# A change to a kernel

A Trainium2 kernel in raw Bass. Each change is traced through the code before it is run; then its result is given, and at the end why.

## The inputs

From the reference program:

~~~python
D_MODEL = 1024
BATCH = 1
SEQ = 256
DEPTH = 1
D_MIX = D_MODEL
CONV_WIDTH = D_MIX // 2
CONV_GROUPS = 8
CONV_K = 3
DN_WIDTH = D_MIX - CONV_WIDTH
DN_HEADS = 4
DN_HEAD_DIM = DN_WIDTH // DN_HEADS
DN_CONV_K = 4
DN_CHUNK = 64
IN_COLS = 3 * CONV_WIDTH + 4 * DN_WIDTH + 2 * DN_HEADS
MEM_LEN = 256
X_HEADS = 4
X_HEAD_DIM = D_MODEL // X_HEADS
PEER_HEADS = 8
PEER_KEYS = 128
PEER_EXPERTS = PEER_KEYS * PEER_KEYS
PEER_TOPK = 16
PEER_QDIM = 128
PEER_HALF = PEER_QDIM // 2
PEER_BLOCK = 128
EPS = 1e-6
DEPTH_2 = 2
GRID_W = 64
CTX_LEN = 256
N_MIXERS = 4
MIX_CONV = 0
MIX_POOL = 1
MIX_MLA = 2
MIX_CHUNK = 3
BRANCH = D_MODEL
CONV_WIDTH_2 = 31
POOL_WINDOWS = (2, 4, 8, 16)
POOL_GROUP = BRANCH // len(POOL_WINDOWS)
MLA_HEADS = D_MODEL // 128
MLA_NOPE = 128
MLA_ROPE = 64
MLA_V = 128
MLA_Q_RANK = 3 * D_MODEL // 8
MLA_KV_RANK = D_MODEL // 4
MLA_KVC = MLA_KV_RANK + MLA_ROPE
MLA_SCALE = (MLA_NOPE + MLA_ROPE) ** -0.5
ROPE_THETA = 10000.0
Q_BLOCK = 128
CHUNK = 128
def setup_inputs(seed=0):
    out = dict(first_inputs(seed))
    for name, value in second_inputs(seed + 1).items():
        if name != "x":
            out[name + "_2"] = value
    return out
def setup_inputs(seed=0):
    import zlib
    import numpy as np
    out = dict(_drawn_inputs(seed))
    spreads = {}
    factors = {'dn_norm': 5.277,
     'norm_x': 8.0,
     'norm_mem': 8.0,
     'norm_ffn': 15.006,
     'norm_final': 2.884,
     'norm_g_2': 3.661,
     'b_mod_2': 6.945,
     'cv_db_2': 8.0,
     'cv_ln_g_2': 7.356,
     'cv_ln_b_2': 33.805,
     'pl_scale_2': 6.447}
    for name, (base, spread) in spreads.items():
        noise = np.random.default_rng([zlib.crc32(name.encode()), seed]).standard_normal(out[name].shape)
        drawn = base * np.exp(spread * noise) if base else spread * noise
        out[name] = jnp.asarray(drawn.astype(out[name].dtype))
    for name, factor in factors.items():
        out[name] = (out[name] * factor).astype(out[name].dtype)
    return out
~~~

## The kernel

This version passes the check below. Parts that the changes do not touch are left out, as marked.

~~~python
from contextlib import ExitStack
import concourse.bass as bass
from concourse import mybir
F32 = mybir.dt.float32
U32 = mybir.dt.uint32
ALU = mybir.AluOpType
ACT = mybir.ActivationFunctionType
AX_X = mybir.AxisListType.X
P = 128
D = 1024
S = 256
KB = D // P
TT = S // P
# ... lines 14 to 21 left out
for _name, _w in (("norm_mix", 8), ("norm_x", 8), ("norm_mem", 8), ("norm_ffn", 8), ("norm_final", 8),
                  ("norm_g0", 8), ("norm_g1", 8), ("conv_w", TAPS * 4), ("dn_conv_w", DN_TAPS * 12),
                  ("dn_norm", 1), ("cv_dw", CV_TAPS * 8), ("cv_db", 8), ("ln_g", 8), ("ln_b", 8),
# ... lines 25 to 30 left out
for _name, _w in (("ones", P), ("eps", 1), ("one", 1), ("iota16", 16), ("ident", P), ("upto", P), ("whole", P),
# ... lines 32 to 37 left out
UNITS = (["q", "k", "v", "b", "c", "h", "z"] + ["mem_k0", "mem_k1", "mem_v0", "mem_v1"]
         + ["mix_out0", "mix_out1", "xq0", "xq1", "xo0", "xo1", "pq0", "pq1"]
         + [f"cv_ab{i}" for i in range(4)] + ["cv_g0", "cv_g1", "cv_out0", "cv_out1"]
         + ["pl_v0", "pl_v1", "pl_g0", "pl_g1", "grp", "pl_out0", "pl_out1"])
CHAIN_UNITS = [["q", "k", "v", "b", "c", "h", "z", "mem_k0", "mem_k1", "mem_v0", "mix_out0", "mix_out1", "xq0", "xq1", "mem_v1",
                "xo0", "xo1", "pq0", "pq1"],
               ["q", "k", "v", "b", "c", "h", "z", "mix_out0", "mix_out1", "xq0", "xq1", "xo0", "xo1", "pq0", "pq1"]]
LAST_UNITS = UNITS[UNITS.index("cv_ab0"):]
LOADS = [(t, u) for t in range(TT) for u in CHAIN_UNITS[t]] + [(2, u) for u in LAST_UNITS]
W_SLOTS = 3
PQ1_SLOT = 3
LOAD_SLOT = ([i % 3 for i in range(len(CHAIN_UNITS[0]) - 1)] + [PQ1_SLOT] + [1 - i % 2 for i in range(len(CHAIN_UNITS[1]))]
             + [i % 3 for i in range(len(LAST_UNITS))])
LOAD_NO = {tu: i for i, tu in enumerate(LOADS)}
LOAD_COUNT = [LOAD_SLOT[:i + 1].count(LOAD_SLOT[i]) for i in range(len(LOADS))]
PAIR_BANKS = 2
# ... lines 54 to 60 stand in the diff
    FIRST_LAST[_u] = _n
    _n += LAST_PAIRS[_u]
FILL_FROM = 9
FILLS = [{}, {}]
for _i, _n in enumerate([f"{u}{g}" for u in ("c", "h", "z") for g in range(4)]
                        + [f"{u}{h}{g}" for u in ("mem_k0", "mem_k1", "mem_v0") for h in "ab" for g in range(4)]):
    FILLS[0].setdefault(FILL_FROM + _i // 2, []).append((_n[:-1], int(_n[-1])))
for _i, _n in enumerate([f"mem_v1{h}{g}" for h in "ab" for g in range(4)]):
    FILLS[0].setdefault(35 + _i // 2, []).append((_n[:-1], int(_n[-1])))
for _i, _n in enumerate([f"{u}{g}" for u in ("c", "h", "z") for g in range(4)]):
    FILLS[1].setdefault(FILL_FROM - 1 + _i, []).append((_n[:-1], int(_n[-1])))
FILLED = [{s + 1: [u for u, g in f if g == 3] for s, f in FILLS[t].items()} for t in range(TT)]
# ... lines 73 to 77 left out
TILE_BANKS = 3
CHAIN_TILES = (["ss_q", "ss_k", "gcum", "gB", "ktok", "vtok", "KK", "QK", "NT"]
               + ["P2", "PT2", "TT2", "P4", "PT4", "TT4", "P8", "TT8", "Y32", "T16", "T32", "TT32", "Y64", "TT64"]
               + ["intraT", "u", "wT"])
TILES = []
for _t in range(TT):
    TILES += ["ss_x.0", "logits.0", "ss_mem.0", "ss_x.1"] if _t == 0 else ["logits.1"]
    TILES += [f"{n}.{_t}" for n in CHAIN_TILES]
    for _c in (2 * _t, 2 * _t + 1):
# ... lines 87 to 93 stand in the diff
ROUNDS = 2 * GROUPS
GATHERS = ROUNDS * TOPK
RING = 8
BATCH = 2
SLOTS = GATHERS // BATCH
PER_GROUP = 2 * TOPK // BATCH
PER_TILE = SLOTS // TT
AUX = ["rep0.0", "rep0.1"]
for _q in range(GROUPS):
# ... lines 103 to 119 left out
H3_PARTS = (slice(0, P), slice(P, S - G), slice(S - G, S))
EARLY = 2
def build(nc, x_t, mem_t, cols_d, c_d, const_d, small_d, keys_d, units_d, grp_d, mod_d, uv_d, out_d, dbg=None):
    with ExitStack() as ctx:
        def sb(name, shape, dt=F32):
            return ctx.enter_context(nc.sbuf_tensor(name, shape, dt))
        sems = {}
        def sem(name):
            if name not in sems:
                sems[name] = ctx.enter_context(nc.semaphore(name))
            return sems[name]
        hA = sb("hA", [P, KB, S])
        xn = sb("xn", [P, KB, S])
        rinv = sb("rinv", [P, 1, S])
        wring = sb("wring", [P, W_SLOTS, KB, 512])
# ... lines 135 to 137 left out
        modc = sb("modc", [P, 48])
        gmod = sb("gmod", [P, 2, KB])
# ... lines 140 to 149 left out
        ps = ctx.enter_context(nc.psum_tensor("ps", [P, 8, 512], F32))
        def col(name, i=0, n=1):
            return cols[:, COLS[name][0] + i:COLS[name][0] + i + n]
        def cst(name):
            return const[:, CONST[name][0]:CONST[name][0] + CONST[name][1]]
        ident, ones = cst("ident"), cst("ones")
        def area(first, n):
            return arena[:, first:first + n]
        def blocks(ap, b):
            return ap.rearrange("p (b t) -> p b t", b=b)
# ... lines 160 to 166 left out
        def tokens(t):
            return slice(t * P, (t + 1) * P)
# ... lines 169 to 182 left out
        pq = blocks(area(R + 4096, 1024), KB)
        keys = blocks(area(R + 5120, 1024), PH)
        M = R + 13 * 512
        qkv = blocks(area(M, 1536), 12)
        sq = blocks(area(M, 1024), KB)
        zT, oT = blocks(area(M, 512), 4), blocks(area(M + 1024, 512), 4)
        qkv_pad = area(M + 1536, 12 * 131).rearrange("p (b t) -> p b t", b=12)
        yT = blocks(area(M + 1536, 1024), KB)
        hc_pad = area(M + 2560, 4 * 130).rearrange("p (b t) -> p b t", b=4)
        M2 = M + 1536 + 12 * 131
        bT = blocks(area(M2, 512), 4)
        S_st = blocks(area(M2 + 512, 512), NH)
        norm2 = area(M2 + 1024, 1024)
        cT, o_norm = blocks(norm2[:, 0:512], 4), norm2[:, 512:1024]
# ... lines 197 to 199 left out
        M3 = M2 + 2048
        mem_kT = blocks(area(M3, 2048), KB)
# ... lines 202 to 221 left out
        hB = blocks(area(12288, 2048), KB)
        ypad = area(0, 8 * 286).rearrange("p (b t) -> p b t", b=KB)
        sgb = blocks(area(2304, 512), 2)
        odd_taps = area(2816, S)
        tap_diag = [area(a, CV_TAPS * P).rearrange("p (a c) -> p a c", a=CV_TAPS) for a in (M4, 14336)]
        yc, gT, ycn = (blocks(area(5120 + 2048 * i, 2048), KB) for i in range(3))
        vpad = area(14336, 8 * 272).rearrange("p (b t) -> p b t", b=KB)
        win = [area(16512 + 544 * i, 544).rearrange("p (b t) -> p b t", b=2) for i in range(4)]
# ... lines 230 to 235 stand in the diff
            counts[name] = counts.get(name, 0) + 1
            ins.then_inc(sem(name), 1)
            return counts[name]
        def signal(eng, name, n=1):
            counts[name] = counts.get(name, 0) + n
            eng.sem_inc(sem(name), n)
        def did(eng, ins, name):
            n = post(ins, name)
            eng.wait_ge(sem(name), n)
            return n
        def need(eng, name, n=1):
            eng.wait_ge(sem(name), n)
        def tile_bank(name):
            return 4 + TILE_NO[name] % TILE_BANKS
        def tile_ps(name):
            return ps[:, tile_bank(name), :]
        def tile_heads(name):
            return blocks(tile_ps(name), NH)
        def tile_ready(eng, name):
            eng.wait_ge(sem("tiles"), TILE_NO[name] + 1)
        def tile_used(ins, name):
            ins.then_inc(sem(f"tile_free{tile_bank(name)}"), 1)
        def tile_used_wait(eng, ins, name):
            tile_used(ins, name)
            eng.wait_ge(sem(f"tile_free{tile_bank(name)}"), TILE_NO[name] // TILE_BANKS + 1)
        def pair_ps(t, name):
            return ps[:, PAIR_NO[t, name] % PAIR_BANKS, :]
        def pair_ready(eng, t, name):
            eng.wait_ge(sem("pairs"), PAIR_NO[t, name] + 1)
        def pair_used_wait(eng, ins, t, name):
            n = PAIR_NO[t, name]
            ins.then_inc(sem(f"pair_free{n % PAIR_BANKS}"), 1)
            eng.wait_ge(sem(f"pair_free{n % PAIR_BANKS}"), n // PAIR_BANKS + 1)
        def last_ps(p):
            return ps[:, p % LAST_BANKS, :]
        def last_ready(eng, p):
            eng.wait_ge(sem("last_pairs"), p + 1)
        def last_used_wait(eng, ins, p):
            ins.then_inc(sem(f"last_free{p % LAST_BANKS}"), 1)
            eng.wait_ge(sem(f"last_free{p % LAST_BANKS}"), p // LAST_BANKS + 1)
        aux_ps = ps[:, 2, :]
        def aux_ready(eng, name):
            eng.wait_ge(sem("aux"), AUX_NO[name] + 1)
        def aux_used_wait(eng, ins, name):
            ins.then_inc(sem("aux_free"), 1)
            eng.wait_ge(sem("aux_free"), AUX_NO[name] + 1)
        def acc_ps(q):
            return ps[:, 7 if q % 2 else 3, 0:256]
        block = ctx.enter_context(nc.Block())
        @block.sync
        def _(sp):
            sp.dma_start(hA[:, :, tokens(0)], x_t[:, :, tokens(0)]).then_inc(sem("x_in0"), 16)
            sp.dma_start(cols[:], cols_d).then_inc(sem("cols_in"), 16)
            for n, (t, u) in enumerate(LOADS):
# ... lines 290 to 293 left out
                if (t, u) == (2, "cv_ab2"):
                    sp.wait_ge(sem("chain_done"), TT)
                    sp.wait_ge(sem("row_free6"), GATHERS // RING)
                    sp.wait_ge(sem("row_free7"), GATHERS // RING)
                elif before and before[-1][0] == 2:
                    sp.wait_ge(sem("last_pairs"), FIRST_LAST[before[-1][1]] + LAST_PAIRS[before[-1][1]])
                elif slot == PQ1_SLOT:
                    sp.wait_ge(sem("pairs"), PAIR_NO[t, "xo1"] + 1)
                elif before:
                    b, v = before[-1]
                    sp.wait_ge(sem("pairs"), PAIR_NO[b, v + "b" if v.startswith("mem") else v] + 1)
                if u == "cv_g0":
                    sp.dma_start(count_inv, const_d[:, NCONST_KEPT:]).then_inc(sem("count_in"), 16)
                if u == "grp":
                    sp.dma_start(wring[:, slot, 0:4, :].rearrange("p k n -> p (k n)"), grp_d).then_inc(sem(f"w_in{slot}"), 16)
                else:
                    a = UNITS.index(u)
                    sp.dma_start(weights(t, u).rearrange("p k n -> p (k n)"),
                                 units_d[a if a < UNITS.index("grp") else a - 1]).then_inc(sem(f"w_in{slot}"), 16)
                if n == 0:
                    sp.dma_start(mem_n, mem_t).then_inc(sem("mem_in"), 16)
                if n == 2:
                    sp.dma_start(hA[:, :, tokens(1)], x_t[:, :, tokens(1)]).then_inc(sem("x_in1"), 16)
            for i in range(4):
                need(sp, "result", 2 * (i + 1))
                sp.dma_start(out_d[:, 2 * i:2 * i + 2], hB[:, 2 * i:2 * i + 2]).then_inc(sem("stored"), 16)
# ... lines 320 to 336 left out
        def _(pe):
            def tile_begin(name):
                n = TILE_NO[name]
                if n >= TILE_BANKS:
                    pe.wait_ge(sem(f"tile_free{tile_bank(name)}"), n // TILE_BANKS)
                return tile_ps(name)
            def sum_channels(name, src, width, ready=None):
                out = tile_begin(name)
                for k in range(KB):
                    if ready:
                        ready(k)
                    mm = pe.matmul(out[:, 0:width], lhsT=ones, rhs=src[:, k, :], start=(k == 0), stop=(k == KB - 1))
                post(mm, "tiles")
            def pair_begin(t, name, first_half):
                n = PAIR_NO[t, name]
                if first_half:
                    load = LOAD_NO[t, name.rstrip("ab") if name.startswith("mem") else name]
                    pe.wait_ge(sem(f"w_in{LOAD_SLOT[load]}"), 16 * LOAD_COUNT[load])
# ... lines 355 to 372 left out
            def quarter(t, name, g):
# ... lines 374 to 376 left out
                half = "ab".index(name[-1]) if memory else 0
# ... lines 378 to 402 left out
                post(mm, "tiles")
# ... lines 404 to 474 left out
                post(mm, "tiles")
# ... lines 476 to 483 left out
                        post(pe.matmul(out, lhsT=ones, rhs=norm2[:, 512 * i:512 * (i + 1)], start=True, stop=True), "tiles")
# ... lines 485 to 559 left out
                        post(mm, "tiles")
# ... lines 561 to 569 left out
                    post(mm, "tiles")
# ... lines 571 to 574 left out
                        post(mm, "tiles")
# ... lines 576 to 578 left out
                post(pe.matmul(out, lhsT=ones, rhs=o_norm, start=True, stop=True), "tiles")
# ... lines 580 to 601 left out
                    post(mm, "tiles")
# ... lines 603 to 609 left out
                    post(mm, "tiles")
# ... lines 611 to 622 left out
                    post(mm, "tiles")
# ... lines 624 to 640 left out
                        post(mm, "tiles")
# ... lines 642 to 670 left out
            post(pe.matmul(aux_ps[:, 0:2 * G], lhsT=ones, rhs=last_sums.rearrange("p i n -> p (i n)"), start=True, stop=True), "aux")
            def first_half():
                load = LOAD_NO[2, "cv_ab0"]
                w = wring[:, LOAD_SLOT[load]]
                pe.wait_ge(sem(f"w_in{LOAD_SLOT[load]}"), 16 * LOAD_COUNT[load])
                p = FIRST_LAST["cv_ab0"]
                out = last_ps(p)
                for t in range(TT):
# ... lines 679 to 681 left out
                    for j in range(2):
                        for k in range(KB):
                            mm = pe.matmul(out[:, j * S + t * P:j * S + (t + 1) * P], lhsT=w[:, k, j * P:(j + 1) * P],
                                           rhs=xn[:, k, tokens(t)], start=(k == 0), stop=(k == KB - 1))
                post(mm, "last_pairs")
            def last_half(u, i, rhs, ready=None, between=None):
                load = LOAD_NO[2, u]
                w = wring[:, LOAD_SLOT[load]]
                p = FIRST_LAST[u] + i
                if i == 0:
                    pe.wait_ge(sem(f"w_in{LOAD_SLOT[load]}"), 16 * LOAD_COUNT[load])
                if p >= LAST_BANKS:
                    pe.wait_ge(sem(f"last_free{p % LAST_BANKS}"), p // LAST_BANKS)
                out = last_ps(p)
                for j in range(2):
                    if j and between:
                        between()
                    for k in range(KB):
                        if ready and i == 0 and j == 0:
                            ready(k)
                        mm = pe.matmul(out[:, j * S:(j + 1) * S], lhsT=w[:, k, (2 * i + j) * P:(2 * i + j + 1) * P],
                                       rhs=rhs[:, k, :], start=(k == 0), stop=(k == KB - 1))
                post(mm, "last_pairs")
            def last_unit(u, rhs, ready=None):
                for i in range(2):
                    last_half(u, i, rhs, ready)
            def squared(n):
                return lambda k: need(pe, "last_squares", 4 * n + k // 2 + 1) if k % 2 == 0 else None
            first_half()
            last_half("cv_ab0", 1, xn)
            for i in range(1, 4):
                last_unit(f"cv_ab{i}", xn)
            last_unit("cv_g0", xn)
            last_half("cv_g1", 0, xn)
# ... lines 716 to 722 stand in the diff
                post(mm, "conv_sums")
            tile_begin("mean")
            for k in (0, 1, 2, 3, 4, 5, 7, 6):
                if k == 7:
                    need(pe, "conv_pe", 1)
                else:
                    need(pe, "conv_dve", k + 1)
                if k == 6:
                    need(pe, "conv_pe", 2)
                mm = pe.matmul(tile_ps("mean")[:, 0:S], lhsT=ones, rhs=yc[:, k, :], start=(k == 0), stop=(k == 6))
# ... lines 733 to 741 stand in the diff
            wg = wring[:, LOAD_SLOT[load]].rearrange("p k n -> p (k n)")[:, 0:2048].rearrange("p (k n) -> p k n", k=8)
            pe.wait_ge(sem(f"w_in{LOAD_SLOT[load]}"), 16 * LOAD_COUNT[load])
            for g in range(4):
                p = FIRST_LAST["grp"] + g
                pe.wait_ge(sem(f"last_free{p % LAST_BANKS}"), p // LAST_BANKS)
                need(pe, "pooled", g + 1)
                for j in range(2):
                    for k in range(2):
                        mm = pe.matmul(last_ps(p)[:, j * S:(j + 1) * S], lhsT=wg[:, 2 * g + k, j * P:(j + 1) * P],
                                       rhs=pooled[:, 2 * g + k, :], start=(k == 0), stop=(k == 1))
                post(mm, "last_pairs")
            last_unit("pl_out0", ycn, ready=lambda k: need(pe, "pl_y", k + 1))
            last_unit("pl_out1", ycn)
        @block.scalar
        def _(act):
            def go(ins, name):
                return did(act, ins, name)
# ... lines 759 to 763 left out
            def inverse_root(src, out, scale, name, tile=None):
                table(True)
                ins = act.activation(out, src, ACT.Ln, bias=cst("eps"), scale=scale)
                if tile:
                    tile_used_wait(act, ins, tile)
                else:
                    go(ins, "act_step")
                go(act.activation(out, out, ACT.Exp, scale=-0.5), name)
# ... lines 772 to 774 left out
            def repeated_tokens(q, i):
# ... lines 776 to 779 left out
                signal(act, "x_rep")
# ... lines 781 to 799 left out
            def h3_shift(part, blocks_of):
                n = H3_PARTS[part]
                need(act, "unshifted0", 2 * part + blocks_of + 1)
                for k in range(4 * blocks_of, 4 * blocks_of + 4):
                    ins = act.activation(xn[:, k, n], xn[:, k, n], ACT.Identity, bias=modc[:, k:k + 1])
# ... lines 805 to 830 left out
            def filled(t, u):
                pair_ready(act, t, u)
                if u == "c":
                    pair_used_wait(act, act.copy(cT, blocks(pair_ps(t, u), 4)), t, u)
                    signal(act, "cT")
                elif u == "z":
                    table(False)
                    pair_used_wait(act, act.activation(zT, blocks(pair_ps(t, u), 4), ACT.Silu), t, u)
                    signal(act, "zT")
                elif u.startswith("mem_k"):
                    b = 4 * int(u[5]) + 2 * "ab".index(u[6])
                    pair_used_wait(act, act.copy(mem_kT[:, b:b + 2, :], blocks(pair_ps(t, u), 2)), t, u)
# ... lines 843 to 847 left out
            def chain(t, step):
# ... lines 849 to 852 left out
                def tile_copy(name, dst, done):
                    tile_ready(act, f"{name}.{t}")
                    tile_used_wait(act, act.copy(dst, tile_heads(f"{name}.{t}")), f"{name}.{t}")
# ... lines 856 to 870 left out
                def qkv_in(i):
# ... lines 872 to 875 left out
                    pair_used_wait(act, act.copy(qkv_pad[:, 4 * i:4 * i + 4, 3:3 + P], blocks(pair_ps(t, u), 4)), t, u)
# ... lines 877 to 919 left out
                pair_used_wait(act, act.copy(bT, blocks(pair_ps(t, "b"), 4)), t, "b")
# ... lines 921 to 951 left out
                for c in (2 * t, 2 * t + 1):
# ... lines 953 to 955 left out
                    tile_used_wait(act, act.copy(oT[:, :, CHUNK * (c % 2):CHUNK * (c % 2 + 1)],
# ... lines 957 to 976 left out
                for g in range(2):
                    step()
                    need(act, "att_max", 2 * t + g + 1)
                    for i in range(2):
                        h_no = 2 * g + i
                        ins = act.activation(prob[:, h_no], tile_ps(f"att_s{g}.{t}")[:, i * S:(i + 1) * S], ACT.Exp,
                                             bias=tiny[:, 14, h_no:h_no + 1], scale=float(S) ** -0.5, accum_out=tiny[:, 15, h_no:h_no + 1])
                        if i:
                            tile_used_wait(act, ins, f"att_s{g}.{t}")
# ... lines 986 to 988 left out
                for g in range(2):
                    step()
                    tile_ready(act, f"att_p{g}.{t}")
                    tile_used_wait(act, act.copy(probT[:, 2 * g:2 * g + 2].rearrange("p h m t -> p (h m t)"), tile_ps(f"att_p{g}.{t}")), f"att_p{g}.{t}")
                    signal(act, "probT")
                for g in range(2):
                    step()
                    tile_ready(act, f"att_o{g}.{t}")
                    tile_used_wait(act, act.copy(ao[:, 4 * g:4 * g + 4], tile_heads(f"att_o{g}.{t}")), f"att_o{g}.{t}")
# ... lines 998 to 1008 left out
                tile_ready(act, f"ss_h2.{t}")
                inverse_root(tile_ps(f"ss_h2.{t}")[:, 0:P], rinv[:, 0, tokens(t)], 1.0 / D, "rinv", f"ss_h2.{t}")
                def score_copy(r, half):
                    name = f"scores{r}{half}.{t}"
                    tile_ready(act, name)
                    if t:
                        need(act, "routed", ROUNDS // 2)
                    dst = all_scores.rearrange("p (q r s n) -> p q r s n", q=4, r=2, s=2)[:, :, r, half, :]
                    tile_used_wait(act, act.copy(dst, tile_heads(name)), name)
                    signal(act, "scores")
# ... lines 1019 to 1034 left out
            def fill():
                for u in FILLED[0].get(at[0], ()):
# ... lines 1037 to 1041 left out
            def beside():
                if at[0] >= EARLY:
                    slot(at[0] - EARLY)
                for u in FILLED[1].get(at[0], ()):
                    if u != "h":
                        filled(1, u)
                at[0] += 1
            chain(1, beside)
            for s in range(CHAIN_STEPS[1] - EARLY, SLOTS):
                slot(s)
            tokens_out(GROUPS - 1)
            table(True)
# ... lines 1054 to 1064 stand in the diff
                    need(act, "glu", k - 1)
                go(act.activation(sgb[:, k % 2], last_ps(FIRST_LAST["cv_ab0"] + k)[:, S:], ACT.Sigmoid), "sig_b")
            def gate_silu(u, i):
                p = FIRST_LAST[u] + i
                last_ready(act, p)
                last_used_wait(act, act.activation(gT[:, 2 * i:2 * i + 2, :], blocks(last_ps(p), 2), ACT.Silu), p)
                signal(act, "gT")
            def sums_root(name, out, done):
                tile_ready(act, name)
                inverse_root(tile_ps(name)[:, 0:S], out, 1.0 / D, done, name)
# ... lines 1075 to 1077 left out
            gate_sigmoid(1)
            for i, b in enumerate((7, 6)):
                for tap in range(CV_TAPS):
                    post(act.activation(tap_diag[i][:, tap], ident, ACT.Copy, scale=col("cv_dw", 8 * tap + b)), "tap_diag")
                    if tap % 10 == 3 and 2 + 4 * i + tap // 10 < KB:
                        gate_sigmoid(2 + 4 * i + tap // 10)
                if i == 0:
                    gate_sigmoid(5)
            for i in range(3):
                gate_silu("cv_g0", i)
# ... lines 1088 to 1094 stand in the diff
            table(True)
            for i in range(4):
                need(act, "centred", i + 1)
                last = post(act.activation(sq_all[:, 2 * i:2 * i + 2, :], yc[:, 2 * i:2 * i + 2, :], ACT.Square), "last_squares")
            need(act, "last_squares", last)
            sums_root("var", rms[:, 0], "last_root")
            table(False)
            for k in range(KB):
                if k == 5:
# ... lines 1104 to 1117 stand in the diff
                last_used_wait(act, act.copy(vpad[:, 2 * i:2 * i + 2, 8:8 + S], blocks(last_ps(p), 2)), p)
                signal(act, "vpad", 1)
            table(False)
            for i in range(4):
                gate_silu("pl_g0", i)
        @block.vector
        def _(dve):
            V = nc.vector
            def go(ins, name="dve_step"):
                return did(dve, ins, name)
            B4 = [P, 2, TOPK, TOPK]
            def route(step, r):
                m = r % (ROUNDS // TT)
# ... lines 1131 to 1133 left out
                def done(ins):
                    post(ins, "route")
                if step == 1:
                    if r % (ROUNDS // TT) < 2:
                        need(dve, "scores", 4 * (r // (ROUNDS // TT)) + 2 * (m + 1))
# ... lines 1139 to 1153 left out
                elif step == 5:
                    so_far()
                    done(V.tensor_copy(topf, topi))
                    done(V.tensor_tensor(cand.rearrange("p (a b) -> p a b", a=TOPK), topv[:, 0].unsqueeze(2).broadcast_to(B4[:1] + B4[2:]),
                                         topv[:, 1].unsqueeze(1).broadcast_to(B4[:1] + B4[2:]), ALU.add))
# ... lines 1159 to 1196 left out
            def group_done(q):
# ... lines 1198 to 1201 left out
                aux_used_wait(dve, V.tensor_tensor(h[:, 1], y[:, 1], h[:, 1], ALU.add), f"back{q}")
# ... lines 1203 to 1208 left out
            def h3_normed(part, blocks_of):
                n = H3_PARTS[part]
                for k in range(4 * blocks_of, 4 * blocks_of + 4):
                    ins = V.scalar_tensor_tensor(out=xn[:, k, n], in0=hA[:, k, n], scalar=gain_both[:, k:k + 1], in1=both[:, 0, n],
                                                 op0=ALU.mult, op1=ALU.mult)
                post(ins, "unshifted0")
            def h3_final(part, blocks_of):
                n = H3_PARTS[part]
                for k in range(4 * blocks_of, 4 * blocks_of + 4):
                    ins = V.scalar_tensor_tensor(out=hB[:, k, n], in0=hA[:, k, n], scalar=col("norm_final", k), in1=rms[:, 0, n],
# ... lines 1219 to 1265 left out
            def chain(t, step):
# ... lines 1267 to 1271 left out
                    go(V.tensor_tensor(x[:, k], h[:, k], col(gain, k.start, n).unsqueeze(2).broadcast_to([P, n, P]), ALU.mult), "xn")
                def rooted(u, dst, done):
                    pair_ready(dve, t, u)
                    pair_used_wait(dve, V.tensor_tensor(dst, blocks(pair_ps(t, u), 4), r.broadcast_to([P, 4, P]), ALU.mult), t, u)
                    signal(dve, done)
                def residual(u, half, gain):
                    k = slice(4 * half, 4 * half + 4)
                    pair_ready(dve, t, u)
                    pair_used_wait(dve, V.tensor_tensor(h[:, k], blocks(pair_ps(t, u), 4), h[:, k], ALU.add), t, u)
# ... lines 1281 to 1289 left out
                    go(V.tensor_tensor(x, x, r.broadcast_to([P, KB, P]), ALU.mult), "xn")
                else:
                    go(V.tensor_copy(qkv_pad[:, :, 0:3], qkv_halo[:]), "pads")
                def qkv_conv(i):
                    need(dve, "qkv_in", 3 * t + i + 1)
                    for b in range(4 * i, 4 * i + 4, 4):
                        for tap in range(DN_TAPS):
                            for k in range(b, b + 4):
                                w = col("dn_conv_w", 12 * tap + k)
                                src = qkv_pad[:, k, tap:tap + P]
                                if tap == 0:
                                    last = post(V.tensor_scalar(qkv[:, k], src, w, None, ALU.mult), "dn_tap")
                                else:
                                    need(dve, "dn_tap", last - 3)
                                    last = post(V.scalar_tensor_tensor(out=qkv[:, k], in0=src, scalar=w, in1=qkv[:, k],
# ... lines 1305 to 1318 left out
                tile_used_wait(dve, V.tensor_tensor(tiny[:, 3], lg[:, 4:8], col("dt_bias", 0, NH), ALU.add), f"logits.{t}")
# ... lines 1320 to 1332 left out
                if t == 0:
                    dve.wait_ge(sem("mem_in"), 16)
                    need(dve, "rinv_mem", 1)
                    for k in range(KB):
                        last = post(V.scalar_tensor_tensor(out=mem_n[:, k], in0=mem_n[:, k], scalar=col("norm_mem", k), in1=rinv_mem,
# ... lines 1338 to 1352 left out
                tile_used_wait(dve, V.tensor_tensor(tiny[:, 11], tile_ps(f"gcum.{t}")[:, 4:8], tiny[:, 9], ALU.subtract), f"gcum.{t}")
                signal(dve, "gcum")
                need(dve, "egB", t + 1)
                tile_used_wait(dve, V.tensor_tensor(E, tile_heads(f"gB.{t}"), each(tiny[:, 9]), ALU.subtract), f"gB.{t}")
# ... lines 1357 to 1365 left out
                tile_used_wait(dve, V.tensor_tensor(kdec, tile_heads(f"ktok.{t}"), each(egd), ALU.mult), f"ktok.{t}")
                tile_ready(dve, f"vtok.{t}")
                tile_used_wait(dve, V.tensor_tensor(vbeta, tile_heads(f"vtok.{t}"), each(beta), ALU.mult), f"vtok.{t}")
# ... lines 1369 to 1372 left out
                tile_used_wait(dve, V.tensor_tensor(Y, tile_heads(f"KK.{t}"), E, ALU.mult), f"KK.{t}")
# ... lines 1374 to 1377 left out
                tile_used_wait(dve, V.tensor_tensor(intra, tile_heads(f"QK.{t}"), E, ALU.mult), f"QK.{t}")
# ... lines 1379 to 1382 left out
                tile_used_wait(dve, V.tensor_tensor(T_T, tile_heads(f"NT.{t}"), mask("ident"), ALU.add), f"NT.{t}")
                signal(dve, "TT_ready")
                def next_power(n):
                    tile_ready(dve, f"PT{n}.{t}")
                    tile_used_wait(dve, V.tensor_copy(NT, tile_heads(f"PT{n}.{t}")), f"PT{n}.{t}")
                    signal(dve, "NT_ready")
                def gather_up(name, dst, op, done):
                    tile_used_wait(dve, V.tensor_tensor(dst, dst, tile_heads(f"{name}.{t}"), op), f"{name}.{t}")
# ... lines 1391 to 1407 left out
                tile_used_wait(dve, V.tensor_copy(T_, tile_heads(f"T16.{t}")), f"T16.{t}")
# ... lines 1409 to 1418 left out
                def short_conv():
                    need(dve, "bT", t + 1)
                    for i in range(TAPS):
                        for b in range(4):
                            src, w = hc_pad[:, b, i:i + P], col("conv_w", 4 * i + b)
                            if i == 0:
                                last = post(V.tensor_scalar(yT[:, b], src, w, None, ALU.mult), "c_tap")
                            else:
                                need(dve, "c_tap", last - 3)
                                last = post(V.scalar_tensor_tensor(out=yT[:, b], in0=src, scalar=w, in1=yT[:, b],
# ... lines 1429 to 1433 left out
                for c in (2 * t, 2 * t + 1):
# ... lines 1435 to 1438 left out
                    if c:
                        tile_ready(dve, f"wS{c}")
                        tile_used_wait(dve, V.tensor_tensor(v_new[rows], u_tok[rows], tile_heads(f"wS{c}")[rows], ALU.subtract), f"wS{c}")
# ... lines 1442 to 1447 left out
                    if c < 3:
                        tile_ready(dve, f"dS{c}")
                        if c:
                            tile_used_wait(dve, V.tensor_tensor(S_st, S_aged, tile_heads(f"dS{c}"), ALU.add), f"dS{c}")
                        else:
                            tile_used_wait(dve, V.tensor_copy(S_st, tile_heads("dS0")), "dS0")
# ... lines 1454 to 1513 left out
                go(V.tensor_tensor(x, x, r.broadcast_to([P, KB, P]), ALU.mult), "xn")
# ... lines 1515 to 1519 left out
            def fill():
                for m in range(counts.get("mod_dot", 0), counts.get("mod_dot", 0) + MOD_STEP.get(at[0], 0)):
# ... lines 1522 to 1526 left out
                    post(V.tensor_tensor_reduce(out=w, in0=w, in1=silu_c, scale=1.0, scalar=0.0,
                                                op0=ALU.mult, op1=ALU.add, accum_out=modc[:, m:m + 1]), "mod_dot")
                if "h" in FILLED[0].get(at[0], ()):
                    gated_conv(0)
                at[0] += 1
            def gated_conv(t):
# ... lines 1533 to 1539 left out
                pair_used_wait(dve, V.tensor_tensor(hc_pad[:, :, 2:2 + P], blocks(pair_ps(t, "h"), 4), cT, ALU.mult), t, "h")
            chain(0, fill)
            at[0] = 0
            def beside():
                if at[0] >= EARLY:
                    slot(at[0] - EARLY)
                if "h" in FILLED[1].get(at[0], ()):
# ... lines 1547 to 1557 left out
            h_last, x_last, f_last, r_last = hA[:, :, n], xn[:, :, n], hB[:, :, n], rms[:, :, n]
            go(V.tensor_tensor(last_sq[:, 0], h_last, h_last, ALU.mult))
            go(V.tensor_tensor(last_sq[:, 1], last_sq[:, 0], each_token(gain2[:]), ALU.mult))
            go(V.tensor_reduce(last_sums, last_sq.rearrange("p i k n -> p i n k"), AX_X, ALU.add), "last_sums")
            go(V.tensor_tensor(x_last, h_last, each_token(gain_both[:]), ALU.mult))
            go(V.tensor_tensor(f_last, h_last, each_token(col("norm_final", 0, KB)), ALU.mult))
            need(dve, "h3_root", 5)
            go(V.tensor_tensor(root1[:, :, n], r_last, r_last, ALU.mult))
            go(V.tensor_tensor(both[:, 0, n], root1[:, 0, n], aux_ps[:, G:2 * G], ALU.mult), "h3_mean")
            go(V.tensor_tensor(f_last, f_last, each_block(r_last), ALU.mult), "h3")
            need(dve, "h3", 5)
            need(dve, "h3_root", 6)
# ... lines 1570 to 1580 stand in the diff
                last_used_wait(dve, V.tensor_tensor(ypad[:, k, 15:15 + S], last_ps(p)[:, 0:S], sgb[:, k % 2], ALU.mult), p)
                signal(dve, "glu", 1)
            def conv_taps(b, first=0, end=CV_TAPS):
                last = counts.get("tap", 0)
                n = P if b == 6 else S
                for tap in range(first, end):
                    w = col("cv_dw", 8 * tap + b)
                    x = ypad[:, b, tap:tap + n]
                    acc = odd_taps[:, 0:n] if tap % 2 else yc[:, b, 0:n]
                    if tap == 0:
                        last = post(V.tensor_scalar(acc, x, w, col("cv_db", b), ALU.mult, ALU.add), "tap")
                    elif tap == 1:
                        last = post(V.tensor_scalar(acc, x, w, None, ALU.mult), "tap")
                    else:
                        need(dve, "tap", last - 1)
                        last = post(V.scalar_tensor_tensor(out=acc, in0=x, scalar=w, in1=acc, op0=ALU.mult, op1=ALU.add), "tap")
                if end == CV_TAPS:
                    need(dve, "tap", last)
                    go(V.tensor_tensor(yc[:, b, 0:n], yc[:, b, 0:n], odd_taps[:, 0:n], ALU.add), "conv_dve")
# ... lines 1600 to 1609 left out
            for i in range(4):
                yi = yc[:, 2 * i:2 * i + 2]
                last = post(V.tensor_tensor(yi, yi, rms.broadcast_to([P, 2, S]), ALU.subtract), "centred")
            need(dve, "centred", last)
            need(dve, "last_root", 1)
            for k in range(KB):
                post(V.tensor_tensor(ycn[:, k], yc[:, k], rms[:, 0], ALU.mult), "standard")
            need(dve, "gT", 3)
            for k in range(KB):
                if k == 6:
# ... lines 1620 to 1627 stand in the diff
                        k = 2 * i + j
                        ins = V.scalar_tensor_tensor(out=dst[:, k], in0=last_ps(p)[:, j * S:(j + 1) * S],
                                                     scalar=modc[:, 24 * layer + 16 + k:24 * layer + 17 + k], in1=src[:, k],
                                                     op0=ALU.mult, op1=ALU.add)
                        if j == 0:
                            go(ins)
# ... lines 1634 to 1644 stand in the diff
                need(dve, "vpad", g + 1)
                src, n = vpad[:, 2 * g:2 * g + 2, :], 272
                for i in range(g + 1):
                    step = 1 << i
                    n -= step
                    go(V.tensor_tensor(win[i][:, :, 0:n], src[:, :, 0:n], src[:, :, step:step + n], ALU.add))
                    src = win[i]
                first = 8 - w // 2
                inv = count_inv[:, g * S:(g + 1) * S].unsqueeze(1).broadcast_to([P, 2, S])
                o = pooled[:, 2 * g:2 * g + 2, :]
                go(V.tensor_tensor(o, src[:, :, first:first + S], inv, ALU.mult))
                go(V.tensor_tensor(o, o, vpad[:, 2 * g:2 * g + 2, 8:8 + S], ALU.subtract), "pooled")
            for g in range(4):
                p = FIRST_LAST["grp"] + g
                need(dve, "gT", 4 + 4)
                last_ready(dve, p)
                for j in range(2):
                    k = 2 * g + j
                    ins = V.scalar_tensor_tensor(out=ycn[:, k], in0=last_ps(p)[:, j * S:(j + 1) * S], scalar=col("pl_scale", k),
                                                 in1=gT[:, k], op0=ALU.mult, op1=ALU.mult)
                    if j == 0:
                        go(ins)
                    else:
                        last_used_wait(dve, ins, p)
                signal(dve, "pl_y", 2)
            gated_residual("pl_out0", hA, hB, 1, "result")
def kernel(**inputs):
# ... lines 1672 to 1682 left out
    w_in = a["w_in"][0]
    g = {n: w_in[:, 512 * i:512 * (i + 1)] for i, n in enumerate(("b", "c", "h", "q", "k", "v", "z"))}
    kv, cv, pv = a["w_xkv"][0], a["cv_w_in_2"][0], a["pl_w_in_2"][0]
    for i in range(2):
        s = slice(512 * i, 512 * (i + 1))
# ... lines 1688 to 1694 left out
    grp = np.ascontiguousarray(a["pl_w_grp_2"][0].reshape(4, 2, P, 256).transpose(2, 0, 1, 3).reshape(P, 2048))
# ... lines 1696 to 1737 left out
~~~

## The check

Each version is built for the chip and then run in the instruction-level simulator with its race detector on. The run must end, and the outputs must be finite and agree with the reference within bounds. A version can fail by a data race, a semaphore race, a deadlock, NaN or inf, wrong values, a read of memory that it has not written, or a refusal by the build. The simulator fills memory that was never written with NaN and refuses most reads of bytes that still belong to an earlier tile.

## Change 1, to the kernel above

~~~diff
--- before.py
+++ after.py
@@ -54,7 +54,7 @@
 PAIRS = [(t, f"{u}{h}") for t in range(TT) for u in CHAIN_UNITS[t] for h in (("a", "b") if u.startswith("mem") else ("",))]
 PAIR_NO = {p: i for i, p in enumerate(PAIRS)}
 LAST_BANKS = 4
-LAST_PAIRS = {u: (4 if u == "grp" else 2) for u in LAST_UNITS}
+LAST_PAIRS = {u: {"grp": 4, "cv_out1": 3}.get(u, 2) for u in LAST_UNITS}
 FIRST_LAST = {}
 _n = 0
 for _u in LAST_UNITS:
@@ -87,7 +87,7 @@
         TILES += ([f"wS{_c}"] if _c else []) + [f"o{_c}"] + ([f"dS{_c}"] if _c < 3 else [])
     TILES += [f"{n}.{_t}" for n in ("ss_o", "ss_h1", "att_s0", "att_s1", "att_p0", "att_p1", "att_o0", "att_o1", "ss_h2",
                                     "scores00", "scores01", "scores10", "scores11")]
-TILES += ["mean", "var", "ss_m1"]
+TILES += ["conv6", "mean", "var", "ss_m1.0", "ss_m1.1"]
 TILE_NO = {n: i for i, n in enumerate(TILES)}
 G = 32
 GROUPS = S // G
@@ -230,6 +230,7 @@
         pooled = blocks(area(18944, 2048), KB)
         count_inv = area(20992, 1024)
         sq_all = blocks(area(M3, 2048), KB)
+        h4_sums = blocks(area(M2, 512), 2)
         rms, root1, both = (area(M3 + 2048 + S * i, S).unsqueeze(1) for i in range(3))
         counts = {}
         def post(ins, name):
@@ -716,7 +717,7 @@
             for i, (b, first, n) in enumerate(((7, 0, S), (6, P, P))):
                 need(pe, "tap_diag", CV_TAPS * (i + 1))
                 need(pe, "glu", b + 1)
-                out = tile_begin("ss_m1")[:, 0:n] if i else ps[:, 7, 0:n]
+                out = tile_begin("conv6")[:, 0:n] if i else ps[:, 7, 0:n]
                 for tap in range(CV_TAPS):
                     mm = pe.matmul(out, lhsT=tap_diag[i][:, tap, :], rhs=ypad[:, b, first + tap:first + tap + n],
                                    start=(tap == 0), stop=(tap == CV_TAPS - 1))
@@ -733,9 +734,39 @@
             post(mm, "tiles")
             last_half("cv_g1", 1, xn, between=lambda: sum_channels("var", sq_all, S, squared(0)))
             last_unit("cv_out0", ycn, ready=lambda k: need(pe, "cv_y", k + 1))
-            last_unit("cv_out1", ycn)
-            sum_channels("ss_m1", sq_all, S, squared(1))
-            last_unit("pl_v0", xn, ready=lambda k: need(pe, "shifted", k + 1))
+            last_half("cv_out1", 0, ycn)
+            def by_tile(u, i, p, t, j, rhs, ready=None):
+                w = wring[:, LOAD_SLOT[LOAD_NO[2, u]]]
+                out = last_ps(p)[:, j * S + t * P:j * S + (t + 1) * P] if u == "pl_v0" else last_ps(p)[:, j * P:(j + 1) * P]
+                for k in range(KB):
+                    if ready:
+                        ready(k)
+                    mm = pe.matmul(out, lhsT=w[:, k, (2 * i + j) * P:(2 * i + j + 1) * P], rhs=rhs[:, k, tokens(t)],
+                                   start=(k == 0), stop=(k == KB - 1))
+                return mm
+            def tile_sums(t):
+                need(pe, "h4_sums", t + 1)
+                out = tile_begin(f"ss_m1.{t}")
+                for i in range(2):
+                    mm = pe.matmul(out[:, 0:P], lhsT=ones, rhs=h4_sums[:, i, tokens(t)], start=(i == 0), stop=(i == 1))
+                post(mm, "tiles")
+            for t in range(TT):
+                p = FIRST_LAST["cv_out1"] + 1 + t
+                pe.wait_ge(sem(f"last_free{p % LAST_BANKS}"), p // LAST_BANKS)
+                by_tile("cv_out1", 1, p, t, 0, ycn)
+                if t:
+                    tile_sums(0)
+                post(by_tile("cv_out1", 1, p, t, 1, ycn), "last_pairs")
+            load = LOAD_NO[2, "pl_v0"]
+            pe.wait_ge(sem(f"w_in{LOAD_SLOT[load]}"), 16 * LOAD_COUNT[load])
+            p = FIRST_LAST["pl_v0"]
+            pe.wait_ge(sem(f"last_free{p % LAST_BANKS}"), p // LAST_BANKS)
+            by_tile("pl_v0", 0, p, 0, 0, xn, lambda k: need(pe, "shifted", k + 1))
+            tile_sums(1)
+            by_tile("pl_v0", 0, p, 0, 1, xn)
+            by_tile("pl_v0", 0, p, 1, 0, xn, lambda k: need(pe, "shifted", KB + k + 1))
+            post(by_tile("pl_v0", 0, p, 1, 1, xn), "last_pairs")
+            last_half("pl_v0", 1, xn)
             for n in ("pl_v1", "pl_g0", "pl_g1"):
                 last_unit(n, xn)
             load = LOAD_NO[2, "grp"]
@@ -1054,11 +1085,6 @@
             aux_ready(act, "h3.2")
             inverse_root(aux_ps[:, 0:G], rms[:, 0, H3_PARTS[2]], 1.0 / D, "h3_root")
             h3_second_root(2)
-            def shifted():
-                for k in range(KB):
-                    need(act, "unshifted", k + 1)
-                    last = post(act.activation(xn[:, k], xn[:, k], ACT.Identity, bias=modc[:, 24 + k:25 + k]), "shifted")
-                need(act, "shifted", last)
             def gate_sigmoid(k):
                 last_ready(act, FIRST_LAST["cv_ab0"] + k)
                 if k >= 2:
@@ -1088,7 +1114,8 @@
             act.wait_ge(sem("conv_sums"), 1)
             go(act.activation(yc[:, 7], ps[:, 7, 0:S], ACT.Identity, bias=col("cv_db", 7)), "conv_pe")
             act.wait_ge(sem("conv_sums"), 2)
-            go(act.activation(yc[:, 6, P:S], tile_ps("ss_m1")[:, 0:P], ACT.Identity, bias=col("cv_db", 6)), "conv_pe")
+            tile_used_wait(act, act.activation(yc[:, 6, P:S], tile_ps("conv6")[:, 0:P], ACT.Identity, bias=col("cv_db", 6)), "conv6")
+            signal(act, "conv_pe")
             tile_ready(act, "mean")
             tile_used_wait(act, act.activation(rms[:, 0], tile_ps("mean")[:, 0:S], ACT.Copy, scale=1.0 / D), "mean")
             signal(act, "mean_sb", 1)
@@ -1104,14 +1131,30 @@
                     gate_silu("cv_g0", 3)
                 need(act, "standard", k + 1)
                 go(act.activation(ycn[:, k], ycn[:, k], ACT.Silu, bias=col("ln_b", k), scale=col("ln_g", k)), "ln_silu")
-            for i in range(4):
+            def h4_squares(i, n):
+                return act.activation(sq_all[:, 2 * i:2 * i + 2, n], hA[:, 2 * i:2 * i + 2, n], ACT.Square)
+            def tile_root(t):
+                tile_ready(act, f"ss_m1.{t}")
+                inverse_root(tile_ps(f"ss_m1.{t}")[:, 0:P], rms[:, 0, tokens(t)], 1.0 / D, "last_root", f"ss_m1.{t}")
+            def shifted(t, half):
+                for k in range(4 * half, 4 * half + 4):
+                    need(act, "unshifted", KB * t + k + 1)
+                    post(act.activation(xn[:, k, tokens(t)], xn[:, k, tokens(t)], ACT.Identity, bias=modc[:, 24 + k:25 + k]), "shifted")
+            for i in range(3):
                 need(act, "h4", 2 * (i + 1))
                 if i == 0:
                     table(True)
-                last = post(act.activation(sq_all[:, 2 * i:2 * i + 2, :], hA[:, 2 * i:2 * i + 2, :], ACT.Square), "last_squares")
-            need(act, "last_squares", last)
-            sums_root("ss_m1", rms[:, 0], "last_root")
-            shifted()
+                go(h4_squares(i, slice(0, S)), "h4_squares")
+            need(act, "h4", 8)
+            go(h4_squares(3, tokens(0)), "h4_squares")
+            tile_root(0)
+            shifted(0, 0)
+            need(act, "h4", 10)
+            go(h4_squares(3, tokens(1)), "h4_squares")
+            shifted(0, 1)
+            tile_root(1)
+            shifted(1, 0)
+            shifted(1, 1)
             for i in range(4):
                 p = FIRST_LAST["pl_v0"] + i
                 last_ready(act, p)
@@ -1570,11 +1613,6 @@
             go(V.tensor_tensor(both[:, :, n], both[:, :, n], r_last, ALU.mult))
             go(V.tensor_tensor(x_last, x_last, each_block(both[:, :, n]), ALU.mult))
             go(V.tensor_tensor(x_last, x_last, each_token(modc[:, 0:KB]), ALU.add), "shifted_last")
-            def norm_mod(src, gain, by):
-                for k in range(KB):
-                    last = post(V.scalar_tensor_tensor(out=xn[:, k], in0=src[:, k], scalar=gain[:, k:k + 1], in1=by,
-                                                       op0=ALU.mult, op1=ALU.mult), "unshifted")
-                need(dve, "unshifted", last)
             def glu(k):
                 p = FIRST_LAST["cv_ab0"] + k
                 need(dve, "sig_b", k + 1)
@@ -1620,8 +1658,10 @@
                     need(dve, "gT", 4)
                 need(dve, "ln_silu", k + 1)
                 post(V.tensor_tensor(ycn[:, k], ycn[:, k], gT[:, k], ALU.mult), "cv_y")
-            def gated_residual(unit0, src, dst, layer, name):
-                for i in range(4):
+            def gated_residual(unit0, src, dst, layer, name, pairs=4, between=None):
+                for i in range(pairs):
+                    if between:
+                        between(i)
                     p = FIRST_LAST[unit0] + i
                     last_ready(dve, p)
                     for j in range(2):
@@ -1634,11 +1674,42 @@
                         else:
                             last_used_wait(dve, ins, p)
                     signal(dve, name, 2)
-            gated_residual("cv_out0", hB, hA, 0, "h4")
+            def squares_added(i, n):
+                need(dve, "h4_squares", i + 1 if n.start == 0 else 5)
+                new = sq_all[:, 2 * min(i, 3):2 * min(i, 3) + 2, n]
+                first = sq_all[:, 0:2, n] if i == 1 else h4_sums[:, :, n]
+                go(V.tensor_tensor(h4_sums[:, :, n], first, new, ALU.add), "h4_sums" if i == 3 else "dve_step")
+            def norm_mod(t, half):
+                for k in range(4 * half, 4 * half + 4):
+                    last = post(V.scalar_tensor_tensor(out=xn[:, k, tokens(t)], in0=hA[:, k, tokens(t)], scalar=gmod[:, 1, k:k + 1],
+                                                       in1=rms[:, 0, tokens(t)], op0=ALU.mult, op1=ALU.mult), "unshifted")
+                need(dve, "unshifted", last)
+            def tile_residual(t):
+                p = FIRST_LAST["cv_out1"] + 1 + t
+                last_ready(dve, p)
+                for j in range(2):
+                    k = 6 + j
+                    ins = V.scalar_tensor_tensor(out=hA[:, k, tokens(t)], in0=last_ps(p)[:, j * P:(j + 1) * P],
+                                                 scalar=modc[:, 16 + k:17 + k], in1=hB[:, k, tokens(t)], op0=ALU.mult, op1=ALU.add)
+                    if j == 0:
+                        go(ins)
+                    else:
+                        last_used_wait(dve, ins, p)
+                signal(dve, "h4", 2)
+            gated_residual("cv_out0", hB, hA, 0, "h4", 3, between=lambda i: squares_added(i - 1, slice(0, S)) if i == 2 else None)
             go(V.memset(vpad[:, :, 0:8], 0.0))
             go(V.memset(vpad[:, :, 8 + S:], 0.0))
+            squares_added(2, slice(0, S))
+            tile_residual(0)
+            squares_added(3, tokens(0))
             need(dve, "last_root", 2)
-            norm_mod(hA, gmod[:, 1], rms[:, 0])
+            norm_mod(0, 0)
+            tile_residual(1)
+            norm_mod(0, 1)
+            squares_added(3, tokens(1))
+            need(dve, "last_root", 3)
+            norm_mod(1, 0)
+            norm_mod(1, 1)
             dve.wait_ge(sem("count_in"), 16)
             for g in range(4):
                 w = 2 << g
~~~

### Trace

1. The hunks in order, with no judgement.
   - `LAST_PAIRS` gives `cv_out1` three pairs, so `FIRST_LAST` shifts after it.
   - `TILES` ends with `"conv6", "mean", "var", "ss_m1.0", "ss_m1.1"` in place of `"mean", "var", "ss_m1"`. This moves `TILE_NO`, the banks 4 to 6 and the `tiles` and `tile_free` thresholds.
   - `h4_sums` is a new 512-column view at `M2`.
   - PE: the second convolution writes `tile_begin("conv6")`.
   - PE: `cv_out1`'s second half and the first half of `pl_v0` are split by token tile, with `tile_sums` between them.
   - ScalarE: the old `shifted` goes. `conv6` is released with `tile_used_wait`. The h4 squares of the last pair (i = 3), the roots and the shifts are done per tile.
   - VectorE: the old `norm_mod` goes. `gated_residual` gains `pairs` and `between`. `squares_added`, `norm_mod(t, half)` and `tile_residual` are added.

2. Pair numbers by hand: `cv_ab0` 0, `cv_ab1` 2, `cv_ab2` 4, `cv_ab3` 6, `cv_g0` 8, `cv_g1` 10, `cv_out0` 12, `cv_out1` 14 to 16, `pl_v0` 17, `pl_v1` 19, `pl_g0` 21, `pl_g1` 23, `grp` 25 to 28, `pl_out0` 29, `pl_out1` 31. `gated_residual(..., 3, ...)` takes 12, 13 and 14, and `tile_residual(t)` takes `FIRST_LAST["cv_out1"] + 1 + t`, which is 15 and 16. The `vpad` loop takes 17 to 20. PE posts `last_pairs` once for each of 14, 15, 16, 17 and 18. SP's wait for a slot last used by `cv_out1` is 14 + 3 = 17, which the post for pair 16 reaches. The pair numbering agrees.

3. Bank reuse of the pairs. Pair 15 uses bank 3 and waits for `last_free3` at 3, given by pairs 3, 7 and 11. Pair 16 uses bank 0 and waits for 4, given by 0, 4, 8 and 12. Pair 17 uses bank 1 and waits for 4, given by 1, 5, 9 and 13. All of these are freed by consumers that run earlier.

4. The tile numbers. Let N be the number of tiles before the tail. Formerly mean = N, var = N+1 and ss_m1 = N+2. Now conv6 = N, mean = N+1, var = N+2, ss_m1.0 = N+3 and ss_m1.1 = N+4. The consumer's wait is `eng.wait_ge(sem("tiles"), TILE_NO[name] + 1)`. It therefore counts every name in the list as one post on `tiles`. Question: does `conv6` post one?

5. The convolution loop is printed whole, part in the hunk and its end just after. It runs `out = tile_begin("conv6")[:, 0:n] if i else ps[:, 7, 0:n]`, then the 31 taps, then `post(mm, "conv_sums")`. There is no post on `tiles`. The next line is `tile_begin("mean")`, and the mean matmuls end with `post(mm, "tiles")`.

6. The value of `tiles` at that point. In the passing version `tile_ready(act, "mean")` waited for N+1, and the mean post must supply the last of these. With fewer than N earlier posts ScalarE would have stalled there. With more it would have read the bank before PE's last matmul was ordered ahead of it. So N posts come before it, and the changed lines add none among them. After mean's post `tiles` is N+1.

7. ScalarE now. It waits for `conv_sums` 1 and writes `yc[:, 7]`. It waits for `conv_sums` 2, copies `conv6`, and takes `tile_used_wait(..., "conv6")`, whose own increment raises `tile_free` for that bank to N//3 + 1; the earlier tiles in that bank gave N//3. This passes, and `signal(act, "conv_pe")` raises it to 2, so PE's `need(pe, "conv_pe", 2)` is met and mean completes. Then `tile_ready(act, "mean")` waits for N+1+1 = N+2, while the count is N+1.

8. Who can supply the missing post? PE goes on to `last_half("cv_g1", 1, xn, between=lambda: sum_channels("var", sq_all, S, squared(0)))`. Its j = 0 matmuls run; then `between` starts var. At k = 0, `squared(0)` calls `need(pe, "last_squares", 1)`, before var's first matmul and so before its `post(mm, "tiles")`.

9. `last_squares` is posted by ScalarE in the loop over `ACT.Square` of `yc`, after `need(act, "centred", i + 1)`. That loop stands after `tile_ready(act, "mean")` on the same queue. Could an earlier post already satisfy it? The old `squared(1)` needed 4 + k//2 + 1, that is 5 to 8, for the second group of four posts, so the first group is this loop; any earlier one would have let var read `sq_all` too soon. So ScalarE waits for var's `tiles` post, and PE waits for ScalarE's square. Neither can move. No other engine posts `tiles` in the printed lines.

10. Could `mean` still be signalled through another route? `mean_sb` is signalled only after the stalled ScalarE instruction, and VectorE's centring subtracts `rms`, which that instruction writes. VectorE's wait lies in left-out lines, but it cannot release ScalarE or PE in any case.

11. The other places, in brief. `h4` counts 2, 4, 6 from three pairs, then 8 and 10 from `tile_residual`, which matches ScalarE's waits. `h4_squares` counts 1, 2, 3, 4, 5; `squares_added(3, tokens(0))` waits for 4 and `tokens(1)` for 5, which is right. `last_root` counts 1, 2, 3 as VectorE expects. The order `norm_mod(0, 0)`, `tile_residual(1)`, `norm_mod(0, 1)`, `squares_added(3, tokens(1))` fits ScalarE's `shifted(0, 0)`, `need(act, "h4", 10)`, `shifted(0, 1)`, `tile_root(1)`, and no cycle appears there.

12. New operands: `h4_sums` lies in SBUF and is written by VectorE before `tile_sums` reads it under `need(pe, "h4_sums", t + 1)`. Both tile halves are written, since i = 1 and 2 cover all of S and i = 3 covers each tile. `M2` formerly held `bT`, last used in the chain. Whether another late view covers those columns depends on left-out lines, and nothing after the stall reaches it.

13. Weighing. The stall is met on every schedule: `conv6` takes a number in `TILES` but its matmuls raise `conv_sums` alone, so each later `tiles` threshold is one too high. The first such wait, for mean on ScalarE, sits in a cycle with PE's wait for `last_squares`. It comes before any of the new per-tile code. The forecast is a deadlock there.

Verdict before the run: it deadlocks (chance of passing: 3 in 100).

### Result

The version deadlocked.

~~~text
DeadlockException: Deadlock detected!
simulate(): machine quiescent with 45 timeline(s) still parked — deadlock:
  core 0 I-10020: parked on SemWait { wait: SyncWait { sync_type: semaphore, id: 96, ant_name: Some("barrier_Pool_Activation_PE_DVE_SP_gather"), wait_mode: sem_ge_imm, wait_value: Some(4), wait_reg: None }, receive_overhead_ns: 8 }
  core 0 I-142: parked on SemWait { wait: SyncWait { sync_type: semaphore, id: 113, ant_name: Some("last_pairs"), wait_mode: sem_ge_imm, wait_value: Some(12), wait_reg: None }, receive_overhead_ns: 0 }
  core 0 I-5026: parked on SemWait { wait: SyncWait { sync_type: semaphore, id: 194, ant_name: Some("last_squares"), wait_mode: sem_ge_imm, wait_value: Some(1), wait_reg: None }, receive_overhead_ns: 29 }
[cut]
~~~

## Trying a fix

Steps 5 to 9 found this fault. I-5026 is PE's wait for `last_squares` 1; I-142 fits SP awaiting `last_pairs` 12, `cv_g1`'s second pair. ScalarE's stalled `tiles` wait is presumably cut. `conv6` must post `tiles`; every later number then agrees.

~~~diff
--- before.py
+++ after.py
@@ -722,5 +722,5 @@
                     mm = pe.matmul(out, lhsT=tap_diag[i][:, tap, :], rhs=ypad[:, b, first + tap:first + tap + n],
                                    start=(tap == 0), stop=(tap == CV_TAPS - 1))
-                post(mm, "conv_sums")
+                post(mm, "tiles" if i else "conv_sums")
             tile_begin("mean")
             for k in (0, 1, 2, 3, 4, 5, 7, 6):
@@ -1114,5 +1114,5 @@
             act.wait_ge(sem("conv_sums"), 1)
             go(act.activation(yc[:, 7], ps[:, 7, 0:S], ACT.Identity, bias=col("cv_db", 7)), "conv_pe")
-            act.wait_ge(sem("conv_sums"), 2)
+            tile_ready(act, "conv6")
             tile_used_wait(act, act.activation(yc[:, 6, P:S], tile_ps("conv6")[:, 0:P], ACT.Identity, bias=col("cv_db", 6)), "conv6")
             signal(act, "conv_pe")
~~~

The last `conv6` matmul now raises `tiles` to N+1, ScalarE waits for exactly that, and mean, var and both `ss_m1` tiles follow in number order. `conv_sums` stops at 1, so a left-out wait for 2 would stall, though none is likely. The per-tile tail has not yet run; its printed counts agree. The main risk is that `h4_sums` at `M2` overlaps a live view hidden by left-out offsets. Chance of passing: 82 in 100.

The patched version passed the check.

The run confirms the cause: with `conv6` posting `tiles`, mean and the per-tile tail run to the end with values in bounds. The patch cures the fault and gives up no overlap, since ScalarE still waits for the same matmul. That no left-out line waits for `conv_sums` 2 was a guess, which the run bears out. The printed lines show no other place to mend. The patched version was not run on a chip.

## Why change 1 failed

The rule comes from `tile_ready`, which waits for `TILE_NO[name] + 1`: each name in `TILES` owes one post on `tiles`, in list order.

Before the change the convolution borrowed the bank of `ss_m1` without a number ahead of mean, and `conv_sums` sufficed. A chip would hang too: the waits form an unsatisfiable cycle, which the Trainium skill's page on debugging hangs names as a usual cause.

The trace in hindsight. The forecast was right, by the right cause. Steps 5, 7 and 8 decided it, and they hold. Step 12's "last used in the chain" for `bT` rested on left-out lines, and step 10 says openly that VectorE's wait is unseen. Step 6 inferred the N earlier posts from the passing run. The patched version's pass fits step 6's count, and in the simulator the per-tile code of steps 11 and 12 ran through without a reported race or wrong value. The pass does not show when `bT` was last used or what VectorE waits for.

To carry over. When a change gives a PSUM user its own number in a list whose position sets semaphore thresholds, check that its producer posts that same semaphore once, in list order, and that its consumer's own wait is still met by a post of that producer.
